# A change to a kernel

A Trainium2 kernel in raw Bass. Each change is traced through the code before it is run; then its result is given, and at the end why.

## The inputs

From the reference program:

~~~python
D_MODEL = 1024
BATCH = 1
SEQ = 2048
DEPTH = 1
SSM_HEADS = 16
SSM_HEAD_DIM = 64
SSM_INNER = SSM_HEADS * SSM_HEAD_DIM
SSM_GROUPS = 4
SSM_HEADS_PER_GROUP = SSM_HEADS // SSM_GROUPS
SSM_STATE = 128
SSM_CONV = 4
SSM_CHUNK = 128
SSM_CONV_DIM = SSM_INNER + 2 * SSM_GROUPS * SSM_STATE
ATTN_HEAD_DIM = 64
ATTN_SLOTS = 8
ATTN_PATTERNS = ((128, 1), (512, 4), (2048, 16))
ATTN_GROUPS = len(ATTN_PATTERNS)
ATTN_Q_WIDTH = ATTN_GROUPS * ATTN_SLOTS * ATTN_HEAD_DIM
ATTN_KV_WIDTH = ATTN_SLOTS * ATTN_HEAD_DIM
ATTN_BLOCK = 128
SC_WIDTH = 512
SC_CONV = 3
N_BRANCH = 3
NORM_EPS = 1e-6
SPLITS = (
    SSM_INNER,
    SSM_CONV_DIM,
    SSM_HEADS,
    ATTN_Q_WIDTH,
    ATTN_KV_WIDTH,
    ATTN_KV_WIDTH,
    ATTN_KV_WIDTH,
    SC_WIDTH,
    SC_WIDTH,
    SC_WIDTH,
    SC_WIDTH,
    N_BRANCH * D_MODEL,
)
IN_WIDTH = sum(SPLITS)
SPLIT_OFFSETS = tuple(int(o) for o in np.cumsum(SPLITS)[:-1])
kernel_name = "hybrid_ssd_dilated_attn_shortconv"
def setup_inputs(seed: int = 0) -> dict:
    key = jax.random.key(seed)
    ks = jax.random.split(key, 16)
    def nrm(k, shape, scale):
        return jax.random.normal(k, shape, jnp.float32) * scale
    x = nrm(ks[0], (BATCH, SEQ, D_MODEL), 1.0)
    norm_pre = 1.0 + nrm(ks[1], (DEPTH, D_MODEL), 0.05)
    norm_post = 1.0 + nrm(ks[2], (DEPTH, D_MODEL), 0.05)
    w_in = nrm(ks[3], (DEPTH, D_MODEL, IN_WIDTH), D_MODEL ** -0.5)
    ssm_conv_w = nrm(ks[4], (DEPTH, SSM_CONV, SSM_CONV_DIM), SSM_CONV ** -0.5)
    ssm_conv_b = nrm(ks[5], (DEPTH, SSM_CONV_DIM), 0.01)
    dt0 = jnp.exp(jax.random.uniform(ks[6], (DEPTH, SSM_HEADS), jnp.float32,
                                     math.log(1e-3), math.log(1e-1)))
    dt_bias = dt0 + jnp.log(-jnp.expm1(-dt0))
    a_log = jnp.log(jax.random.uniform(ks[7], (DEPTH, SSM_HEADS), jnp.float32, 1.0, 16.0))
    d_skip = 1.0 + nrm(ks[8], (DEPTH, SSM_HEADS), 0.05)
    ssm_norm = 1.0 + nrm(ks[9], (DEPTH, SSM_INNER), 0.05)
    sc_conv_w = nrm(ks[10], (DEPTH, SC_CONV, SC_WIDTH), SC_CONV ** -0.5)
    p_ssm = nrm(ks[11], (DEPTH, SSM_INNER, D_MODEL), SSM_INNER ** -0.5)
    p_attn = nrm(ks[12], (DEPTH, ATTN_KV_WIDTH, D_MODEL), ATTN_KV_WIDTH ** -0.5)
    p_sc = nrm(ks[13], (DEPTH, SC_WIDTH, D_MODEL), SC_WIDTH ** -0.5)
    w_out = nrm(ks[14], (DEPTH, D_MODEL, D_MODEL), D_MODEL ** -0.5)
    return {"x": x, "norm_pre": norm_pre, "norm_post": norm_post, "w_in": w_in,
            "ssm_conv_w": ssm_conv_w, "ssm_conv_b": ssm_conv_b, "dt_bias": dt_bias,
            "a_log": a_log, "d_skip": d_skip, "ssm_norm": ssm_norm, "sc_conv_w": sc_conv_w,
            "p_ssm": p_ssm, "p_attn": p_attn, "p_sc": p_sc, "w_out": w_out}
def setup_inputs(seed=0):
    import zlib
    import numpy as np
    out = dict(_drawn_inputs(seed))
    spreads = {}
    factors = {'ssm_conv_b': 6.037, 'd_skip': 9.164}
    for name, (base, spread) in spreads.items():
        noise = np.random.default_rng([zlib.crc32(name.encode()), seed]).standard_normal(out[name].shape)
        drawn = base * np.exp(spread * noise) if base else spread * noise
        out[name] = __import__('jax').numpy.asarray(drawn.astype(out[name].dtype))
    for name, factor in factors.items():
        out[name] = (out[name] * factor).astype(out[name].dtype)
    return out
~~~

## The kernel

This version passes the check below. Parts that the changes do not touch are left out, as marked.

~~~python
import itertools
from contextlib import ExitStack
import concourse.bass as bass
from concourse import mybir
F32 = mybir.dt.float32
F32R = mybir.dt.float32r
ALU = mybir.AluOpType
ACT = mybir.ActivationFunctionType
P = 128
SEQ, DM = 2048, 1024
KC = DM // P
TILES = SEQ // P
BANK = 512
SPANS = SEQ // BANK
HEADS, HDIM, GROUPS, STATE = 16, 64, 4, 128
SSM = HEADS * HDIM
HALF = SEQ // 2
GW = SSM // GROUPS
SLOTS, PATTERNS = 8, ((128, 1), (512, 4), (2048, 16))
KV = SLOTS * HDIM
PAIR = 2 * HDIM
OUT_W = HDIM + 1
SC = 512
# ... lines 24 to 31 left out
C_U = C_G + KV
C_B, C_C, C_GSC = C_U + SC, C_U + 2 * SC, C_U + 3 * SC
C_MERGE = C_U + 4 * SC
IN_W = C_MERGE + 3 * DM
# ... lines 36 to 52 left out
        return [self.sem(f"{name}{i}") for i in range(n)]
def wait_alone(eng, sem, value, carrier):
    eng.wait_ge(sem, value)
# ... lines 56 to 62 stand in the diff
B11, B21, B12, B22 = range(4)
PAD = 4
def columns(u):
    kind, i, _ = SETS[u]
    if kind == "sc":
        f = i // 2 * P
        return (C_B + f, C_GSC + f) if i % 2 else (C_U + f, C_C + f)
    first = {"z": C_Z, "xbc": C_XBC, "q": C_Q, "kv": C_Q + 3 * KV, "g": C_G, "gates": C_MERGE}[kind]
    return first + 2 * P * i, first + 2 * P * i + P
def stage_slots(u):
# ... lines 73 to 75 left out
    if kind == "sc":
# ... lines 77 to 80 left out
def stores_before(u, slot):
    return before(u, lambda x: stage_slots(x).get(slot, 0))
def posted_by_act(u):
    return {"z": 2, "g": 2, "q": 2, "xbc": 2, "sc": SETS[u][1] % 2, "kv": 0, "gates": 0}[SETS[u][0]]
def posted_by_dve(u):
    return {"z": 0, "g": 0, "q": 2, "xbc": 2, "sc": 2, "kv": 0, "gates": 0}[SETS[u][0]]
# ... lines 87 to 92 left out
def padded(kind):
    return kind in ("q", "xbc", "sc")
def projection_stage(nc, w, d, kept, wt, v, v_all, ident, eps, spare):
    BPREP, TSTEP, DT, CHAIN = 1, 9, (41, 44), 46
    with ExitStack() as stack:
        s = Scope(nc, stack)
        cleared, cleared_sems = s.cleared_sem, lambda name, n: [s.cleared_sem(f"{name}{i}") for i in range(n)]
        inner = s.sb("p_ops", [P, 2, 2, 4, BANK], F32R)
        raw_b = s.sb("p_rawb", [P, 2, KC, P])
        sums = s.sb("p_sums", [P, 4, BANK])
        stage = s.sb("p_stage", [P, 4, HALF])
# ... lines 104 to 113 left out
        raw = [wt["raw"][:, 0], wt["raw"][:, 1], raw_b[:, 0], raw_b[:, 1]]
        w_hi, w_lo = wt["w_hi"], wt["w_lo"]
# ... lines 116 to 141 left out
        raw_loaded = cleared_sems("p_raw_loaded", 4)
        sums_made, first_hi, hi_made, w_made, prod = (
# ... lines 144 to 168 left out
        def wait_stage(eng, u, slot):
            n = stores_before(u, slot)
            if n:
                eng.wait_ge(stored[slot], 16 * n)
# ... lines 173 to 182 left out
        with nc.Block() as block:
            @block.sync
            def _(sp):
                def load_raw(u):
                    for m, col in enumerate(columns(u)):
                        slot = u % 2 * 2 + m
                        sp.dma_start(raw[slot], w["w_in"][0, :, col:col + P].rearrange("(c p) n -> p c n", p=P)
                                     ).then_inc(raw_loaded[slot], 16)
                def store_set(u):
                    kind, i, half = SETS[u]
                    tokens = slice(half * HALF, (half + 1) * HALF)
                    if kind == "q":
                        for part in range(2):
                            for m in range(2):
                                tile, slot = 2 * i + m, 2 * part + m
# ... lines 198 to 203 left out
                                for sl in range(2):
                                    to = d["qs"][tile, sl, part * HDIM:(part + 1) * HDIM].rearrange("p (r m) -> p r m", r=r)
                                    sp.dma_start(to[:, :, half * n:(half + 1) * n], stage[sl * HDIM:(sl + 1) * HDIM, slot
                                                                                          ].rearrange("p (r m) -> p r m", r=r)
                                                 ).then_inc(stored[slot], 16)
# ... lines 209 to 212 left out
                    else:
                        for m in range(2):
# ... lines 215 to 218 left out
                            slot = u % 2 * 2 + m
                            sp.dma_start(d[kind][2 * i + m, :, tokens], stage[:, slot]).then_inc(stored[slot], 16)
                def load_x(n):
                    sp.dma_start(x_tile(n), w["x"][0, n * P:(n + 1) * P, :]).then_inc(x_loaded[n], 16)
                def load_first(m):
                    sp.dma_start(raw[m], w["w_in"][0, :, columns(0)[m]:columns(0)[m] + P].rearrange("(c p) n -> p c n", p=P)
                                 ).then_inc(raw_loaded[m], 16)
# ... lines 226 to 235 left out
                for u in range(NSETS):
                    if u + 2 < NSETS:
                        sp.wait_ge(w_made, PRODUCTS * (u + 1))
# ... lines 239 to 244 left out
                    if BPREP - 1 <= u < BPREP + 7:
# ... lines 246 to 248 left out
                        sp.dma_start(work[:, :DM], w["x"][0, (8 + j) * P:(9 + j) * P, :]).then_inc(bx_loaded, 16)
# ... lines 250 to 256 left out
                    if TSTEP - 1 <= u < TSTEP + 4:
# ... lines 258 to 260 left out
                        else:
                            sp.wait_ge(tb_made, 4 * c)
                            sp.dma_start(d["t"][:, :, (c - 1) * BANK:c * BANK].rearrange("b p t -> p b t"),
                                         work[:, :4 * BANK].rearrange("p (b t) -> p b t", b=4)).then_inc(tb_stored, 16)
                        if c < 4:
                            if c:
                                sp.wait_ge(tb_stored, 16 * c)
                            sp.dma_start(work[:, :4 * BANK].rearrange("p (b t) -> p b t", b=4),
                                         d["h"][:, :, c * BANK:(c + 1) * BANK].rearrange("b p t -> p b t")
                                         ).then_inc(tb_loaded, 16)
                    if u == 1:
                        sp.dma_start(dt_raw[:], w["w_in"][0, :, C_DT:C_DT + HEADS].rearrange("(c p) n -> p c n", p=P)
# ... lines 273 to 287 left out
                    if u == TURN - 2:
                        sp.wait_ge(dt_turned, 1)
                        sp.dma_start(work[:, :4 * BANK], d["h"][B11]).then_inc(op_loaded[0], 16)
# ... lines 291 to 299 left out
                    if u == NSETS - 2:
                        last = TURN + sum(n for _, n in SECOND_HALF[:4])
                        for slot in range(4):
                            sp.wait_ge(stored[slot], 16 * stores_before(last, slot))
                        sp.wait_ge(post_made, before(last, posted_by_dve))
                        sp.dma_start(work[:, :SEQ].rearrange("p (b t) -> p b t", t=P), d["xbc"][:, :, :P].rearrange("b p t -> p b t")
# ... lines 306 to 312 stand in the diff
                sp.dma_start(op_flat(1, 1).bitcast(F32), d["h"][B12]).then_inc(b12_loaded, 16)
                store_set(NSETS - 1)
                for slot in range(4):
                    sp.wait_ge(stored[slot], 16 * stores_before(NSETS, slot))
# ... lines 317 to 319 left out
            def _(pool):
# ... lines 321 to 326 left out
                def lo(u, k):
                    pool.wait_ge(hi_made, PRODUCTS * (u - 1) + k + 1)
                    tt(w_lo[:, k], weight(u, k), w_hi[:, k], ALU.subtract).then_inc(w_made, 1)
                def add_sums(u):
                    a11, a12, a21, a22 = (raw[u % 2 * 2 + m][:, 4 * k:4 * k + 4].rearrange("p c n -> p (c n)")
# ... lines 332 to 334 left out
                    tt(sums[:, 1], sums[:, 0], a11, ALU.subtract).then_inc(sums_made, 1)
                    tt(sums[:, 2], a21, a11, ALU.subtract).then_inc(sums_made, 1)
                    pool.wait_ge(sums_made, 4 * u + 2)
                    tt(sums[:, 3], a12, sums[:, 1], ALU.subtract).then_inc(sums_made, 1)
                def first_set():
                    a11, a12, a21, a22 = (raw[m][:, 4 * k:4 * k + 4].rearrange("p c n -> p (c n)")
                                          for m in range(2) for k in range(2))
                    def split(k):
                        pool.tensor_copy(w_hi[:, k], weight(0, k)).then_inc(first_hi, 1)
                        pool.wait_ge(first_hi, k + 1)
                        tt(w_lo[:, k], weight(0, k), w_hi[:, k], ALU.subtract).then_inc(w_made, 1)
                    pool.wait_ge(raw_loaded[0], 16)
                    split(0)
                    pool.wait_ge(raw_loaded[1], 16)
                    tt(sums[:, 0], a21, a22, ALU.add).then_inc(sums_made, 1)
                    pool.wait_ge(sums_made, 1)
                    tt(sums[:, 1], sums[:, 0], a11, ALU.subtract).then_inc(sums_made, 1)
# ... lines 352 to 354 left out
                    tt(sums[:, 2], a21, a11, ALU.subtract).then_inc(sums_made, 1)
# ... lines 356 to 358 left out
                    tt(sums[:, 3], a12, sums[:, 1], ALU.subtract).then_inc(sums_made, 1)
# ... lines 360 to 363 left out
                    tt(op_flat(5, 1), b_raw[B22], op_flat(5, 0), ALU.subtract).then_inc(op_ready[5], 1)
# ... lines 365 to 371 left out
                for u in range(1, NSETS):
                    for m in range(2):
                        pool.wait_ge(raw_loaded[u % 2 * 2 + m], 16 * (u // 2 + 1))
                    if u > 1:
                        pool.wait_ge(hi_made, PRODUCTS * (u - 1))
                    pool.wait_ge(w_made, PRODUCTS * u - 1)
# ... lines 378 to 382 left out
                tt(flat_lo, raw[1].rearrange("p c n -> p (c n)"), flat_hi, ALU.subtract).then_inc(unit_made, 1)
                pool.wait_ge(unit_made, 1)
            @block.tensor
            def _(pe):
# ... lines 387 to 411 left out
                for u in range(NSETS):
                    half = SETS[u][2]
                    for k in range(PRODUCTS):
                        bank = acc[:, bank_of[k]]
                        if u in (0, TURN):
                            pe.wait_ge(op_ready[k], half + 1)
                        if u == 0 and k == 1:
                            pe.wait_ge(ev_act, 12)
                        pe.wait_ge(w_made, PRODUCTS * u + k + 1)
# ... lines 421 to 448 left out
                        if k == 2 and u - 1 in DT:
                            pe.wait_ge(dt_taken, half + 1)
# ... lines 451 to 465 left out
            def _(act):
# ... lines 467 to 478 left out
                def split_op(k, of):
                    act.activation(op_flat(k, 0), of, ACT.Copy).then_inc(op_hi[k], 1)
# ... lines 481 to 497 left out
                for c in range(4):
                    act.wait_ge(t_made, c + 5)
                    act.activation(ops[1][:, 0, c], acc[:, CV + c], ACT.Copy).then_inc(t2_hi, 1)
                split_op(2, b_raw[B11])
                split_op(4, b_raw[B21])
                def product_one(u):
# ... lines 504 to 506 left out
                    act.activation(p1 if u else p1_first, acc[:, X], ACT.Copy).then_inc(p1_made, 1)
                def split_weight(u, k):
# ... lines 509 to 511 left out
                    else:
                        act.wait_ge(raw_loaded[u % 2 * 2 + weight_of[k][1]], 16 * (u // 2 + 1))
                    act.activation(w_hi[:, k], weight(u, k), ACT.Copy).then_inc(hi_made, 1)
                def finish(u, m):
                    kind, i, half = SETS[u]
# ... lines 517 to 520 left out
                    elif kind == "q":
# ... lines 522 to 524 left out
                        act.activation(stage[:, m].bitcast(F32R).rearrange("p (r m) -> p r m", r=r),
                                       body[m].rearrange("p (m r) -> p r m", r=r), ACT.Copy).then_inc(posted, 1)
# ... lines 527 to 537 left out
                for u in range(NSETS):
                    late = u and SETS[u - 1][0] == "xbc"
                    product_one(u)
                    for k in range(PRODUCTS):
# ... lines 542 to 564 left out
                        if k == 0 and u - 1 in DT:
                            half = SETS[u][2]
                            act.wait_ge(dt_prod, half + 1)
# ... lines 568 to 588 left out
                act.activation(op_flat(1, 0), op_flat(1, 1).bitcast(F32), ACT.Copy).then_inc(b12_hi, 1)
                act.wait_ge(unit_loaded, 32)
                act.wait_ge(prod, PRODUCTS * NSETS - 1)
                act.activation(w_hi[:].rearrange("p k n -> p (k n)")[:, 2 * DM:3 * DM], raw[1].rearrange("p c n -> p (c n)"),
                               ACT.Copy).then_inc(unit_hi, 1)
# ... lines 594 to 596 left out
            def _(dve):
# ... lines 598 to 605 left out
                def lo_of(k, of, use):
                    dve.wait_ge(op_hi[k], use)
                    tt(op_flat(k, 1), of, op_flat(k, 0).bitcast(F32), ALU.subtract).then_inc(op_ready[k], 1)
# ... lines 609 to 614 left out
                for c in range(1, KC, 2):
                    ts(stage_flat[:, c * BANK:(c + 1) * BANK], acc[:, c], w_pre[:, c:c + 1], None, ALU.mult).then_inc(ev_dve, 1)
# ... lines 617 to 621 left out
                part = lambda b, c: b_raw[b][:, c * BANK:(c + 1) * BANK]
                for c in range(4):
                    stt(part(B11, c), acc[:, c], w_pre[:, c:c + 1], part(B11, c), ALU.mult, ALU.subtract).then_inc(t_made, 1)
# ... lines 625 to 630 left out
                tt(op_flat(1, 1), t2_raw, op_flat(1, 0).bitcast(F32), ALU.subtract).then_inc(op_ready[1], 1)
                dve.wait_ge(ev_act, 12)
                tt(b_raw[B12], b_raw[B12], b_raw[B22], ALU.subtract).then_inc(t_made, 1)
# ... lines 634 to 637 left out
                tt(b_raw[B21], b_raw[B21], t2_raw, ALU.subtract).then_inc(t_made, 1)
                def convolve(u, m, taps):
                    kind, i, half = SETS[u]
# ... lines 641 to 658 left out
                def finish(u):
                    kind, i, half = SETS[u]
                    done = before(u, posted_by_dve)
                    if kind == "q":
                        for m in range(2):
# ... lines 664 to 666 left out
                            tt(stage[:, 2 + m].bitcast(F32R).rearrange("p (r m) -> p r m", r=r),
                               body[m].rearrange("p (m r) -> p r m", r=r), stage[:, m].rearrange("p (r m) -> p r m", r=r),
                               ALU.subtract).then_inc(post_made, 1)
# ... lines 670 to 697 left out
                for u in range(NSETS):
                    kind, i, half = SETS[u]
# ... lines 700 to 707 left out
                    if TSTEP <= u < TSTEP + 4:
                        c = u - TSTEP
                        part = lambda b: work[:, b * BANK:(b + 1) * BANK]
                        dve.wait_ge(tb_loaded, 16 * (c + 1))
                        tt(part(B11), part(B12), part(B11), ALU.subtract).then_inc(tb_made, 1)
                        tt(part(B12), part(B12), part(B22), ALU.subtract).then_inc(tb_made, 1)
                        dve.wait_ge(tb_made, 4 * c + 2)
                        tt(part(B22), part(B22), part(B11), ALU.subtract).then_inc(tb_made, 1)
                        dve.wait_ge(tb_made, 4 * c + 3)
                        tt(part(B21), part(B21), part(B22), ALU.subtract).then_inc(tb_made, 1)
# ... lines 718 to 771 left out
                    if u - 1 in DT:
                        dve.wait_ge(dt_turned, half + 1)
# ... lines 774 to 780 left out
                        dve.wait_ge(dt_made, 2 * half + 1)
# ... lines 782 to 785 left out
                    if u == CHAIN:
# ... lines 787 to 801 left out
                        stt(v["a"].rearrange("p (c h) -> p c h", h=HEADS), v["dt"].rearrange("p (c h) -> p c h", h=HEADS), -1.0,
                            alog_b[:].unsqueeze(1).to_broadcast([P, TILES, HEADS]), ALU.mult, ALU.mult).then_inc(chain_dve, 1)
# ... lines 804 to 811 left out
                    if kind == "xbc":
                        convolve(u, 0, (3, 2))
                    if u == NSETS - 1:
                        dve.wait_ge(b12_hi, 1)
                        tt(op_flat(1, 1), op_flat(1, 1).bitcast(F32), op_flat(1, 0).bitcast(F32), ALU.subtract
                           ).then_inc(b12_made, 1)
                    if u == CHAIN + 1:
# ... lines 819 to 821 left out
                        tt(t0, ps_last, v["cs"], ALU.subtract).then_inc(chain_dve, 1)
# ... lines 823 to 826 left out
                dve.wait_ge(b12_made, 1)
        s.clear()
def load_keys(sp, d, k_raw, pair, sl, loaded):
# ... lines 830 to 836 stand in the diff
    dt, cs, ecs, elast, wdec, tri, dskip = (v[n] for n in ("dt", "cs", "ecs", "elast", "wdec", "tri", "dskip"))
    with ExitStack() as stack:
        s = Scope(nc, stack)
# ... lines 840 to 846 left out
        xdt = s.sb("s_xdt", [P, SSM + HDIM])
# ... lines 848 to 852 left out
        g_out = raw[:, 1].rearrange("p (a c) n -> p a (c n)", a=2)
# ... lines 854 to 856 left out
        acc = s.ps("s_acc", [P, BANK])
# ... lines 858 to 866 left out
        stored, carried = s.sem("s_stored"), s.sem("s_carried")
        raw_loaded, w_hi_made, g_stored = s.sem("s_raw_loaded"), s.sem("s_whi_r"), s.sems("s_g_stored", 2)
# ... lines 869 to 878 left out
        w_made = s.sem("s_w_made")
        item_made = s.sem("s_item_made")
        item_taken = s.sem("s_item_taken")
        def heads(ap):
            return ap.rearrange("p (h q) -> p h q", q=HDIM)
        def spread(ap, n, width=HDIM):
            return ap.unsqueeze(2).to_broadcast([P, n, width])
        with nc.Block() as block:
            @block.sync
            def _(sp):
                def load_chunk(c, k, first=False):
                    at = bass.ds(c * P, P)
                    if not first:
                        sp.dma_start(xbc_t[:, k], d["xbc"][:, :, at].rearrange("b p t -> p b t")).then_inc(loaded[k], 16)
                    sp.dma_start(z_t[:, k], d["z"][:, :, at].rearrange("b p t -> p b t")).then_inc(z_loaded[k], 16)
                def load_sums(c, k):
                    sp.dma_start(sums[k].rearrange("p h l -> p (h l)"), d["cs"][bass.ds(c, 1)].rearrange(
# ... lines 896 to 906 stand in the diff
                    for k in range(2):
                        c = 2 * i + k
                        if last and k:
                            sp.wait_ge(y_made, 4 * c + 8)
                            sp.dma_start(wt["work"][:, 0], d["kv"][SLOTS // 2]).then_inc(first["v"], 16)
                            sp.wait_ge(z_transposed, c + 1)
                            sp.dma_start(spare[:, :SEQ].bitcast(F32), d["qs"][0, 0]).then_inc(first["q0"], 16)
                        if not (last and k):
                            sp.wait_ge(y_made, 4 * c + 8)
# ... lines 916 to 935 stand in the diff
                with sp.Fori(0, PAIRS - 1) as i:
                    chunks(i, False)
                chunks(PAIRS - 1, True)
                sp.wait_ge(stored, 16 * TILES + 16)
                for j in range(2):
                    sp.wait_ge(g_stored[j], 16 * UNITS + 16)
# ... lines 942 to 949 stand in the diff
                def chunks(i, last):
                    for k in range(2):
                        c = 2 * i + k
                        at = bass.ds(c * HEADS, HEADS)
                        wait_alone(pool, x_tok_ready, c + 1, carried)
                        pool.tensor_tensor(heads(xdt[:, :SSM]), heads(x_tok[:]), spread(dt[:, at], HEADS), ALU.mult
                                           ).then_inc(xdt_ready, 1)
                        wait_alone(pool, state_made, c + 1, carried)
                        pool.tensor_tensor(heads(sdec[:]), heads(state[:]), spread(elast[:, at], HEADS), ALU.mult
                                           ).then_inc(sdec_ready, 1)
                        wait_alone(pool, update_made, c + 1, carried)
                        pool.tensor_tensor(heads(xdec[:]), heads(x_tok[:]), spread(wdec[:, at], HEADS), ALU.mult
                                           ).then_inc(xdec_ready, 1)
# ... lines 963 to 973 stand in the diff
                with pool.Fori(0, PAIRS - 1) as i:
                    chunks(i, False)
                chunks(PAIRS - 1, True)
            @block.tensor
            def _(pe):
                pe.sem_inc(y_made, 8)
                pe.sem_inc(update_made, 1)
                pe.sem_inc(item_made, 4)
                flat_y = ps_y[:].rearrange("p b a q -> p b (a q)")
                with pe.Fori(0, PAIRS) as i:
                    for k in range(2):
# ... lines 985 to 995 stand in the diff
                                pe.matmul(acc[:], w_hi[:, slot, b], hi, start=b == 0, stop=False)
                                pe.matmul(acc[:], w_hi[:, slot, b], lo, start=False, stop=False)
                                last = pe.matmul(acc[:], w_lo[:, slot, b], hi, start=False, stop=b == KC - 1)
                            if part == 1:
                                last.then_inc(item_made, 1)
                        def group(g):
                            pe.wait_ge(mix_made, 4 * c + g + 3)
                            pe.wait_ge(y_taken, 4 * c + g + 1)
                            for j in range(4):
                                at = slice(j * HDIM, (j + 2) * HDIM)
                                pe.matmul(flat_y[:, g % 2, at], mix[:, g % 2, j], xdt[:, g * GW + j * HDIM:
                                          g * GW + (j + 2) * HDIM], start=True, stop=True)
# ... lines 1008 to 1018 left out
                        for g in range(GROUPS):
                            last = pe.matmul(ps_m[:, BANK + g * P:BANK + (g + 1) * P], b_t[:, g], c_t[:, g],
                                             start=True, stop=True)
                        last.then_inc(cb_ready, 1)
                        gates(0)
# ... lines 1024 to 1027 left out
                        last.then_inc(z_transposed, 1)
                        pe.wait_ge(xdt_ready, c + 1)
                        pe.wait_ge(state_made, c + 1)
# ... lines 1031 to 1040 stand in the diff
                        for g in range(GROUPS):
# ... lines 1042 to 1049 stand in the diff
                            last = pe.transpose(ps_m[:, b * P:(b + 1) * P], yn[:, b * P:(b + 1) * P], ident[:])
                        last.then_inc(out_made, 1)
            @block.scalar
            def _(act):
                act.sem_inc(decay_made, 2)
                act.sem_inc(fall_made, 4)
                act.sem_inc(out_taken, 1)
# ... lines 1057 to 1063 stand in the diff
                    if g == 0:
                        act.wait_ge(sums_loaded[k], 16 * use + 16)
                    act.wait_ge(mix_made, 4 * c + g + 1)
                    for j in range(4):
                        last = act.activation(fall[:, g % 2, j], sums[k][:, 4 * g + j], ACT.Relu,
                                              bias=cs[:, bass.ds(c * HEADS + 4 * g + j, 1)], scale=-1.0)
# ... lines 1070 to 1075 left out
                    decay(c, g)
                def chunks(i, last_pair):
                    for k in range(2):
# ... lines 1079 to 1085 stand in the diff
                        act.activation(x_tok[:], ps_x[:], ACT.Copy).then_inc(x_tok_ready, 1)
                        act.wait_ge(b_transposed, c + 1)
                        act.wait_ge(update_made, c + 1)
# ... lines 1089 to 1098 stand in the diff
                            last = act.activation(yn[:, at], yg[:, at], ACT.Square, accum_out=ss[:, g:g + 1])
                        last.then_inc(squared, 1)
                        act.wait_ge(squared, c + 1)
# ... lines 1102 to 1108 stand in the diff
                                       ).then_inc(out_taken, 1)
                falls(0, 0, 0, 0)
                with act.Fori(0, PAIRS - 1) as i:
                    chunks(i, False)
                chunks(PAIRS - 1, True)
            @block.vector
            def _(dve):
                dve.sem_inc(mix_made, 2)
# ... lines 1117 to 1124 stand in the diff
                    for k in range(2):
                        c = 2 * i + k
                        dve.wait_ge(cb_ready, c + 1)
                        tt(cbm[:], ps_m[:, BANK:].rearrange("p (g l) -> p g l", l=P),
# ... lines 1129 to 1135 left out
                        def take(g):
                            at = slice(g * GW, (g + 1) * GW)
                            dve.wait_ge(y_made, 4 * c + g + 9)
                            tt(heads(y[:, at]), heads(ps_y[:, g % 2, 1]), spread(ecs[:, bass.ds(c * HEADS + 4 * g, 4)], 4),
# ... lines 1140 to 1166 left out
def load_first_block(sp, w, d, raw, y_lo, loaded):
    for c in range(8):
        sp.dma_start(y_lo[c].bitcast(F32), d["y_ssm"][c, :, :HALF]).then_inc(loaded, 16)
    for p, at, n in (("p_ssm", 0, 8), ("p_sc", 8, 4)):
        sp.dma_start(raw[:, at:at + n], w[p][0, :, :P].rearrange("(c p) n -> p c n", p=P)).then_inc(loaded, 16)
# ... lines 1172 to 1175 left out
def attention_stage(nc, w, d, ident, raw, y_lo, work, spare, first, split, att_all, handed, att_stored):
    NB, PAIRS = TILES, SLOTS // 2
# ... lines 1178 to 1192 left out
    with ExitStack() as stack:
# ... lines 1194 to 1250 left out
        def evacuate_v(eng, parity, copy, which):
# ... lines 1252 to 1255 left out
            copy(v_tok[:, g, quarter * 4:quarter * 4 + 4].rearrange("p b (s q) -> p b s q", q=OUT_W)[:, :, :, :HDIM],
                 ps_t[:, turn_of["v", *which] % 4].rearrange("p b (s q) -> p b s q", q=HDIM)).then_inc(t_taken[parity], 1)
# ... lines 1258 to 1261 left out
        def split_hi(act, unit, sl):
            act.wait_ge(k_loaded, 32 * unit + 32)
            act.wait_ge(s_made, NS + NS // 2 * (unit - 1))
            act.activation(k_hi[:, sl], k_raw, ACT.Copy).then_inc(k_hi_made, 1)
        def split_first_hi(act, n):
            if n == 0:
                act.wait_ge(k_loaded, 32)
            act.activation(k_hi[:, 0, quarter(n)], k_raw[:, quarter(n)], ACT.Copy).then_inc(k_hi_made, 1)
# ... lines 1270 to 1273 left out
        def split_lo(pool, unit, sl):
            pool.wait_ge(k_hi_made, unit + FIRST)
            pool.tensor_tensor(k_lo[:, sl], k_raw, k_hi[:, sl].bitcast(F32), ALU.subtract).then_inc(k_made, 1)
# ... lines 1277 to 1284 left out
        with nc.Block() as block:
            @block.sync
            def _(sp):
# ... lines 1288 to 1308 left out
                for i in range(PAIRS):
                    load_k(i, 1, 2 * i + 1)
                    load_q(i, 1, 2 * i + 1, 0)
                    if i + 1 < PAIRS:
                        sp.wait_ge(v_turned, NV * i + NV)
                        sp.dma_start(v_t, d["kv"][5 + i]).then_inc(v_loaded, 16)
# ... lines 1315 to 1322 left out
                sp.wait_ge(stored[0], 16 * stores[0] * (PAIRS + 1))
            @block.gpsimd
            def _(pool):
# ... lines 1326 to 1346 left out
                pool.wait_ge(handed["w_hi"], 1)
                pool.tensor_tensor(next_w_lo, raw[:, :FIRST_W], next_w_hi.bitcast(F32), ALU.subtract).then_inc(handed["w"], 1)
# ... lines 1349 to 1430 left out
            def _(act):
# ... lines 1432 to 1438 left out
                for j in range(ALL + 2):
# ... lines 1440 to 1452 left out
                    if j == ALL - 20:
                        act.wait_ge(next_loaded, 160)
                        act.wait_ge(s_made, NS + NS // 2 * (2 * PAIRS - 1))
                        copy(next_w_hi, raw[:, :FIRST_W]).then_inc(handed["w_hi"], 1)
                    if j in y_at:
                        c = y_at[j]
                        act.wait_ge(s_made, scored(2 * PAIRS, c * HALF // SEQ))
# ... lines 1460 to 1502 left out
def merge_branches_stage(nc, w, d, ident, raw, y_lo_of_ssd, work, spare, split_keys, att_all, total_odd, handed,
                         att_stored, stored, out_ahead):
    NM, UNITS, LATE, FULL, SECOND, AHEAD, SSM_N = DM // P, 20, 4, 8, 12, 3, 8
    with ExitStack() as stack:
# ... lines 1507 to 1509 left out
        w_hi, w_lo = (x[:].rearrange("p k (c n) -> p k c n", n=P) for x in split_keys)
# ... lines 1511 to 1529 left out
        partial_loaded, raw_loaded = s.sems("b_partial_loaded", 2), s.sems("b_raw_loaded", 2)
        w_hi_made, w_made, y_hi_made, y0_made = (handed[n] for n in ("w_hi", "w", "y_hi", "y0"))
# ... lines 1532 to 1558 left out
        with nc.Block() as block:
            @block.sync
            def _(sp):
                def load_weights(first, u, branches=None):
                    m = u - (0 if first == 0 else LATE if first < SECOND else SECOND)
                    for br, (_, p, at, n) in enumerate(BRANCHES):
                        if branches is not None and br not in branches:
                            continue
                        if chunks_of(first).start <= at < chunks_of(first).stop:
                            sp.wait_ge(w_made, LATE if first == LATE else LATE + 2 + br if branches is not None else u)
# ... lines 1569 to 1658 left out
            def _(pool):
# ... lines 1660 to 1662 left out
                def split(u, k, at):
                    if at.start == 0:
                        first = slice(0, SSM_N)
                        pool.wait_ge(w_first_hi, whole_unit(u) + 1 if isinstance(u, int) else u - 3)
                        tt(w_lo[:, k, first], raw[:, first], w_hi[:, k, first].bitcast(F32), ALU.subtract
                           ).then_inc(w_first_made, 1)
                        at = slice(SSM_N, at.stop)
                    pool.wait_ge(w_hi_made, u + 1)
                    tt(w_lo[:, k, at], raw_of(u if at.start == 12 else 0, at), w_hi[:, k, at].bitcast(F32), ALU.subtract
                       ).then_inc(w_made, 1)
# ... lines 1673 to 1695 left out
            def _(act):
# ... lines 1697 to 1712 left out
                def split(u, k, at, raw_at):
                    if isinstance(u, int) and LATE <= u < FULL:
                        act.wait_ge(late_loaded[u - LATE], 16)
                    else:
                        act.wait_ge(raw_loaded[0], raw_at[0])
                    v = u - 2
                    if not isinstance(u, int) or v >= FULL:
                        act.wait_ge(acc_made[2], v - FULL + 1)
                    elif v >= LATE:
                        act.wait_ge(acc_made[v % 2], v // 2 + 3)
                    elif v >= 0:
                        act.wait_ge(acc_made[1], v + 1)
                    if at.start == 0:
                        first = slice(0, SSM_N)
                        copy(w_hi[:, k, first], raw[:, first]).then_inc(w_first_hi, 1)
                        act.wait_ge(raw_loaded[1], raw_at[1])
                        at = slice(SSM_N, at.stop)
                    copy(w_hi[:, k, at], raw_of(u if at.start == 12 else 0, at)).then_inc(w_hi_made, 1)
                def weights_of_windows(pair):
# ... lines 1732 to 1734 left out
                    for g in (1, 2):
                        for a in range(SLOTS // 2):
                            for h in range(2):
                                part = att[:, 1, g, a, h * OUT_W:h * OUT_W + HDIM]
                                last = act.activation(part, part, ACT.Copy, scale=ex[:, 1, g, 2 * a + h:2 * a + h + 1])
                    last.then_inc(share_made, 1)
                def gates(u, use):
                    for lane, _ in use:
                        n = use_of(lane, u)
                        act.wait_ge(gate_loaded[lane], 16 * n + 16)
                        act.activation(gate[:, lane], gate[:, lane], ACT.Sigmoid).then_inc(gate_made[lane], 1)
# ... lines 1746 to 1916 left out
def output_stage(nc, w, d, out, eps, raw, y_lo, work, spare, split, att_all, total_stored, out_ahead):
    with ExitStack() as stack:
        s = Scope(nc, stack)
        w_hi = [split[c // 4][:].rearrange("p k (c n) -> p (k c) n", n=DM)[:, c % 4] for c in range(KC)]
        w_lo = y_lo
# ... lines 1922 to 1934 left out
        w_hi_made, w_made = s.sem("o_whi_r"), s.sem("o_w_made")
# ... lines 1936 to 2045 left out
def build(nc, w, out):
# ... lines 2047 to 2056 left out
    with ExitStack() as stack:
# ... lines 2058 to 2065 left out
            wt = {"raw": k.sb("raw", [P, 2, KC, P]), "w_hi": k.sb("w_hi", [P, PRODUCTS, BANK], F32R),
                  "w_lo": k.sb("w_lo", [P, PRODUCTS, BANK], F32R), "work": work}
# ... lines 2068 to 2074 left out
        with ExitStack() as inner:
            k = Scope(nc, inner)
            raw = k.sb("b_raw", [P, 16, P])
            y_lo = k.sb("b_ylo_ssd", [P, 8, HALF], F32R)
            y_lo = [y_lo[:, c] for c in range(8)]
            split = [k.sb("key_hi", [P, 2, SEQ], F32R), k.sb("key_lo", [P, 2, SEQ], F32R)]
# ... lines 2081 to 2101 left out
~~~

## The check

Each version is built for the chip and then run in the instruction-level simulator with its race detector on. The run must end, and the outputs must be finite and agree with the reference within bounds. A version can fail by a data race, a semaphore race, a deadlock, NaN or inf, wrong values, a read of memory that it has not written, or a refusal by the build. The simulator fills memory that was never written with NaN and refuses most reads of bytes that still belong to an earlier tile.

## Change 1, to the kernel above

~~~diff
--- before.py
+++ after.py
@@ -56,7 +56,8 @@
     eng.sem_inc(carrier, 1)
 PRODUCTS = SUMS = 7
 FIRST_HALF = (("gates", 12), ("kv", 4), ("g", 2), ("q", 6), ("xbc", 8), ("sc", 8), ("z", 4))
-SECOND_HALF = (("z", 4), ("q", 6), ("xbc", 8), ("sc", 8), ("g", 2), ("kv", 4))
+SECOND_HALF = (("z", 4), ("q", 6), ("xbc", 8), ("sc", 8), ("gates", 4), ("g", 2), ("kv", 4))
+GATES_AHEAD = 2 * dict(SECOND_HALF)["gates"]
 SETS = [(kind, i, half) for half, kinds in enumerate((FIRST_HALF, SECOND_HALF)) for kind, n in kinds for i in range(n)]
 NSETS = len(SETS)
 TURN = sum(n for _, n in FIRST_HALF)
@@ -306,7 +307,7 @@
                                      ).then_inc(chunk_loaded, 16)
                 sp.wait_ge(w_made, PRODUCTS * (NSETS - 1))
                 for slot in range(2):
-                    col = C_MERGE + (1 - slot) * P
+                    col = C_MERGE + (GATES_AHEAD + 1 - slot) * P
                     sp.dma_start(raw[slot], w["w_in"][0, :, col:col + P].rearrange("(c p) n -> p c n", p=P)
                                  ).then_inc(unit_loaded, 16)
                 sp.wait_ge(prod, PRODUCTS * (NSETS - 1) + 2)
@@ -830,7 +831,7 @@
     for half in range(2):
         sp.dma_start(k_raw[HDIM * half:HDIM * (half + 1)], d["kv"][pair, HDIM * sl:HDIM * (sl + 1)]).then_inc(loaded, 16)
 def ssd_gates_stage(nc, w, d, h, wt, v, ident, eps, spare, first):
-    PAIRS, UNITS, ITEMS = TILES // 2, 3 * DM // P, 6
+    PAIRS, UNITS, ITEMS = TILES // 2, 3 * DM // P - GATES_AHEAD, 4
     raw = wt["raw"]
     w_hi, w_lo = (wt[n][:].rearrange("p k n -> p (k n)")[:, :3 * DM].rearrange("p (s c n) -> p s c n", s=3, c=KC)
                   for n in ("w_hi", "w_lo"))
@@ -896,11 +897,11 @@
                         "o h l -> o (h l)").to_broadcast([P, HEADS * P])).then_inc(sums_loaded[k], 16)
                 def load_unit(u):
                     sp.wait_ge(w_made, u)
-                    sp.dma_start(raw[:, 0], w["w_in"][0, :, bass.ds(C_MERGE + P * u, P)].rearrange(
+                    sp.dma_start(raw[:, 0], w["w_in"][0, :, bass.ds(C_MERGE + P * GATES_AHEAD + P * u, P)].rearrange(
                         "(c p) n -> p c n", p=P)).then_inc(raw_loaded, 16)
                 def store_item(i, j):
                     sp.wait_ge(item_taken, ITEMS * i + j + 2)
-                    sp.dma_start(d["gates"][bass.ds(3 * i + j // 2, 1), :, HALF + j % 2 * BANK:HALF + (j % 2 + 1) * BANK
+                    sp.dma_start(d["gates"][bass.ds(GATES_AHEAD + 2 * i + j // 2, 1), :, HALF + j % 2 * BANK:HALF + (j % 2 + 1) * BANK
                                             ].rearrange("o p t -> p (o t)"), g_out[:, j % 2]
                                  ).then_inc(g_stored[j % 2], 16)
                 def chunks(i, last):
@@ -916,20 +917,19 @@
                             load_chunk(c + 1, 1 - k)
                             sp.wait_ge(fall_made, 4 * c + 4)
                             load_sums(c + 1, 1 - k)
-                            load_unit(3 * i + 2 + k)
-                        store_item(i, 3 * k)
-                        store_item(i, 3 * k + 1)
-                        if k and not last:
-                            load_unit(3 * i + 4)
+                        if not last:
+                            load_unit(c + 2)
+                        store_item(i, 2 * k)
                         if last and k:
                             sp.wait_ge(y_made, 4 * c + 12)
                             load_keys(sp, d, wt["work"][:, 1], 0, 0, first["k"])
                             sp.wait_ge(fall_made, 4 * c + 8)
                             sp.dma_start(spare[:, SEQ:].bitcast(F32), d["qs"][4, 0]).then_inc(first["q1"], 16)
-                        store_item(i, 3 * k + 2)
+                        store_item(i, 2 * k + 1)
                         sp.wait_ge(out_taken, c + 2)
                         sp.dma_start(d["y_ssm"][:, :, bass.ds(c * P, P)].rearrange("b p t -> p b t"), y_out[:]
                                      ).then_inc(stored, 16)
+                sp.sem_inc(raw_loaded, 16)
                 load_sums(0, 0)
                 load_chunk(0, 0, first=True)
                 sp.dma_start(norm_b[:], w["ssm_norm"][0:1, :].to_broadcast([P, SSM])).then_inc(norm_loaded, 16)
@@ -942,8 +942,8 @@
             @block.gpsimd
             def _(pool):
                 def split(u, slot):
-                    pool.wait_ge(raw_loaded, 16 * u - 16)
-                    wait_alone(pool, item_made, 2 * u, carried)
+                    pool.wait_ge(raw_loaded, 16 * u)
+                    wait_alone(pool, item_made, 2 * u + 2, carried)
                     pool.tensor_copy(w_hi[:, slot], raw[:, 0]).then_inc(w_hi_made, 1)
                     pool.wait_ge(w_hi_made, u)
                     pool.tensor_tensor(w_lo[:, slot], raw[:, 0], w_hi[:, slot], ALU.subtract).then_inc(w_made, 1)
@@ -963,11 +963,8 @@
                         pool.wait_ge(gated, c + 1)
                         pool.tensor_tensor(heads(xd[:]), heads(x_tok[:]), spread(dskip[:], HEADS), ALU.mult
                                            ).then_inc(xd_made, 1)
-                        if k == 0:
-                            split(3 * i + 2, 1)
-                        elif not last:
-                            split(3 * i + 3, 2)
-                            split(3 * i + 4, 0)
+                        if not (last and k):
+                            split(c + 1, 2 * k)
                 pool.sem_inc(xd_made, 1)
                 pool.memset(xdt[:, SSM:], 0.0)
                 pool.memset(state[:], 0.0).then_inc(state_made, 1)
@@ -985,11 +982,11 @@
                         c = 2 * i + k
                         b_t, c_t = xbc_t[:, k, 8:12], xbc_t[:, k, 12:16]
                         def gates(half):
-                            j, part = 3 * k + half // 2, half % 2
-                            slot = (j // 2 + 2) % 3
+                            j, part = 2 * k + half // 2, half % 2
+                            slot = 2 - 2 * k
                             if part == 0:
                                 if j % 2 == 0:
-                                    pe.wait_ge(w_made, 3 * i + j // 2 + 1)
+                                    pe.wait_ge(w_made, c + 1)
                                 pe.wait_ge(item_taken, ITEMS * i + j + 1)
                             for b in range(4 * part, 4 * part + 4):
                                 hi, lo = (h[:, 2 * (j % 2) + b // 4, q, b % 4] for q in range(2))
@@ -1031,10 +1028,8 @@
                         group(0)
                         gates(1)
                         group(1)
-                        gates(2)
                         group(2)
                         group(3)
-                        gates(3)
                         pe.wait_ge(b_tok_ready, c + 1)
                         pe.wait_ge(xdec_ready, c + 1)
                         pe.wait_ge(cbm_ready, c + 1)
@@ -1042,8 +1037,8 @@
                             last = pe.matmul(ps_m[:, g * GW:(g + 1) * GW], b_tok[:, g * P:(g + 1) * P],
                                              xdec[:, g * GW:(g + 1) * GW], start=True, stop=True)
                         last.then_inc(update_made, 1)
-                        gates(4)
-                        gates(5)
+                        gates(2)
+                        gates(3)
                         pe.wait_ge(yn_made, c + 1)
                         pe.wait_ge(state_made, c + 2)
                         for b in range(KC):
@@ -1057,7 +1052,6 @@
                 act.sem_inc(stored, 16)
                 act.sem_inc(item_taken, 1)
                 act.sem_inc(loaded[0], 16)
-                act.activation(w_hi[:, 0], raw[:, 0], ACT.Copy).then_inc(w_hi_made, 1)
                 for j in range(2):
                     act.sem_inc(g_stored[j], 16)
                 def falls(c, k, use, g):
@@ -1079,7 +1073,7 @@
                         c = 2 * i + k
                         def take_item(j):
                             act.wait_ge(item_made, ITEMS * i + j + 5)
-                            act.wait_ge(g_stored[j % 2], 48 * i + 16 * (j // 2) + 16)
+                            act.wait_ge(g_stored[j % 2], 32 * i + 16 * (j // 2) + 16)
                             act.activation(g_out[:, j % 2], acc[:], ACT.Copy).then_inc(item_taken, 1)
                         act.wait_ge(x_transposed, c + 1)
                         act.wait_ge(xd_made, c + 1)
@@ -1089,10 +1083,9 @@
                         act.activation(b_tok[:], ps_m[:, :BANK], ACT.Copy).then_inc(b_tok_ready, 1)
                         decay(c, 0)
                         decays(c, k, i, 1)
-                        take_item(3 * k)
                         decays(c, k, i, 2)
                         decays(c, k, i, 3)
-                        take_item(3 * k + 1)
+                        take_item(2 * k)
                         act.wait_ge(gated, c + 2)
                         for g in range(GROUPS):
                             at = slice(g * GW, (g + 1) * GW)
@@ -1102,7 +1095,7 @@
                         act.activation(std[:], ss[:], ACT.Sqrt, bias=eps[:], scale=1.0 / GW).then_inc(std_made, 1)
                         if not (last_pair and k):
                             falls(c + 1, 1 - k, i + k, 0)
-                        take_item(3 * k + 2)
+                        take_item(2 * k + 1)
                         act.wait_ge(out_made, c + 1)
                         act.wait_ge(stored, 16 * c + 16)
                         act.activation(y_out[:], ps_m[:].rearrange("p (b t) -> p b t", t=P), ACT.Copy
@@ -1117,8 +1110,6 @@
                 dve.sem_inc(y_taken, 2)
                 dve.sem_inc(gated, 1)
                 dve.sem_inc(w_made, 1)
-                dve.wait_ge(w_hi_made, 1)
-                dve.tensor_tensor(w_lo[:, 0], raw[:, 0], w_hi[:, 0].bitcast(F32), ALU.subtract).then_inc(w_made, 1)
                 dve.wait_ge(norm_loaded, 16)
                 tt, stt = dve.tensor_tensor, dve.scalar_tensor_tensor
                 with dve.Fori(0, PAIRS) as i:
~~~

### Trace

1. The hunks in order.
- `SECOND_HALF` gains `("gates", 4)` after `sc`, and `GATES_AHEAD` = 8 is new. `NSETS` goes from 44+32 to 44+36 = 80.
- The end of the projection loads units `GATES_AHEAD + 1 - slot` into `raw[0]` and `raw[1]`.
- `UNITS` becomes 24-8 = 16 and `ITEMS` becomes 4.
- `load_unit` and `store_item` are offset by 8 tiles, with 2 units per pair.
- SP loads `c + 2`, stores two items per chunk, and adds `sp.sem_inc(raw_loaded, 16)`.
- Pool `split` has new waits, with one split per chunk into slot `2 * k`.
- PE runs `gates(0..3)` per chunk with slot `2 - 2 * k`; `gates(4)` and `gates(5)` are gone.
- ACT loses its first `w_hi` copy, takes two items per chunk, and counts 32 per pair on `g_stored`.
- DVE loses the first `w_lo` subtraction and its `w_made` increment, but keeps `dve.sem_inc(w_made, 1)`.

2. Do fixed set indices in the projection break? `TURN` is still 12+4+2+6+8+8+4 = 44, so `DT = (41, 44)`, `CHAIN = 46`, `TSTEP` and `BPREP` name the same sets. `last = TURN + sum(n for _, n in SECOND_HALF[:4])` is still 44+26 = 70, because gates is the fifth entry. The early `xbc` load now starts at u = 78 and waits for the same stores. Four extra sets keep the parity of `g` and `kv`, so their raw and stage slots do not move.

3. Do the new sets name the right columns and tiles? Set 70 is `("gates", 0, 1)`: its columns are `C_MERGE` and `C_MERGE + P`, stored to `d["gates"][2 * i + m, :, tokens]` with tokens 1024..2047. Sets 70..73 cover tiles 0..7, exactly `GATES_AHEAD`. The step from `sc` to a set with no posting is new. The code that fills `stage` for gates and finishes `sc` is left out, so nothing is concluded from it; the counts go through `before(u, ...)` and adapt.

4. Preloaded weights. `col = C_MERGE + (GATES_AHEAD + 1 - slot) * P` puts unit 1 (tile 9) in `raw[0]` and unit 0 (tile 8) in `raw[1]`. ACT's `w_hi[...][:, 2 * DM:3 * DM]` and Pool's `flat_lo` place unit 0 in slot 2. With k = 0, PE's slot is `2 - 2 * k` = 2, which matches. Raw slots 0 and 1 were read by set 78, covered by `PRODUCTS * (NSETS - 1)`.

5. Slots of later units. In chunk c = 0, `split(1, 0)` fills slot 0, and chunk 1 reads slot 0. In chunk 1, `split(2, 2)` fills slot 2, read by chunk 2. At c = 14, `split(15, 0)` runs; c = 15 runs none. Unit u reuses the slot of u-2, whose items leave `item_made` at 4+2(u-1) = 2u+2, the new wait. For u = 1 that is 4, the PE's seed. For u = 8 it is 18, after units 0..6. The overwrite is ordered.

6. Raw buffer. `split(1)` waits `raw_loaded` 16, now SP's seed; the data arrived under `act.wait_ge(unit_loaded, 32)` in the earlier stage. `load_unit(2)` waits `w_made` 2, after `split(1)` has read `raw[:, 0]`. `split(2)` waits 32. The last load is at c = 13 for unit 15, making 16+16*14 = 240 = 16*15. `w_hi_made` reaches u on `split(u)` without ACT's removed increment, so `pool.wait_ge(w_hi_made, u)` fits.

7. Items and stores. The item index is 4i+j. PE waits `item_taken` 4i+j+1, ACT waits `item_made` 4i+j+5, and the store waits `item_taken` 4i+j+2; the seeds 1 and 4 fit. Each `g_out` half has had 2i + j//2 stores, hence 32i + 16(j//2) + 16. The final wait is 16*16+16 = 272, with 16 stores per half. The top tile is 8+14+1 = 23, in bounds.

8. Deadlock? PE's `gates(2)` needs `take_item(2 * k)`, which follows ACT's `decays(..., 3)`. Those need the mixes of groups 0 and 1, and PE issues all groups before `gates(2)`. SP's `load_unit(c + 2)` waits for Pool's split in chunk c, which needs `x_tok` of chunk c, `update_made` and `gated` of chunk c-1, and a raw load from chunk c-1. SP's later stores in chunk c are not needed for that. No cycle appears in the printed lines.

9. Who increments `w_made`, and in what order? DVE does `sem_inc(w_made, 1)` at its start; Pool adds one per split. PE at c = 0 does `pe.wait_ge(w_made, 1)`. Before the change, Pool's first increment was in `split(2)`, behind `raw_loaded` 16, behind `load_unit(2)`'s `sp.wait_ge(w_made, 2)`, so both DVE increments came first.

Now `split(1)` waits on other engines only for `raw_loaded` 16 (SP's seed) and `item_made` 4 (PE's seed). Could earlier Pool waits order it behind DVE? `x_tok_ready` 1 comes from ACT, which waits `x_transposed` and `xd_made`; ACT's `falls(0, 0, 0, 0)` waits `mix_made` 1, which is an earlier DVE increment. `state_made` 1 is Pool's own memset and `update_made` 1 is PE's seed. `gated` 1 is DVE's `sem_inc(gated, 1)`, which stands directly before `sem_inc(w_made, 1)`, so observing it does not imply the next one. The Trainium skill states that engines have separate instruction streams and synchronize only through semaphores (big-picture page).

10. Is Pool's increment ordered after PE's wait instead? PE's `gates(0)` in chunk 0 follows the cb matmuls, and `split(1)` waits for no item of chunk 0. Thus PE's `w_made >= 1` can be met by DVE's seed or by Pool's `split(1)`, two unordered increments from two engines. The value read would be harmless, since slot 2 was filled in the earlier stage, but the wait is ambiguous. PE's transposes before `gates(0)` are partly left out; a wait there on later DVE work could close this, but no printed line does.

11. Weighing. Slots, counts, tiles and end waits agree. The remaining fault is the seed of `w_made` left on DVE while the removal of the ACT and DVE split made Pool's first increment independent of it. The detector would be expected to report a semaphore race on `w_made`; should it accept this, the version would likely pass. The forecast is a semaphore race, with moderate confidence.

Verdict before the run: it fails with a semaphore race (chance of passing: 42 in 100).

### Result

The version failed with a semaphore race.

~~~text
SemaphoreRace: Pool (I-15556) increments semaphore 144:s_w_made from 1 to 2 and is not ordered after PE (I-25210)'s wait for it >= 1, which can be met by DVE (I-16444) (incremented it to 1) and also by this update: on hardware the wait may pass after either.
~~~

## Trying a fix

Steps 9 and 10 found this fault: Pool I-15556 is the `w_made` increment of `split(1)`, PE I-25210 the wait in `gates(0)` for at least 1, DVE I-16444 the seed. The repair must order Pool's increment behind the seed.

~~~diff
--- before.py
+++ after.py
@@ -974,4 +974,5 @@
             @block.tensor
             def _(pe):
+                pe.sem_inc(w_made, 1)
                 pe.sem_inc(y_made, 8)
                 pe.sem_inc(update_made, 1)
@@ -1110,5 +1111,4 @@
                 dve.sem_inc(y_taken, 2)
                 dve.sem_inc(gated, 1)
-                dve.sem_inc(w_made, 1)
                 dve.wait_ge(norm_loaded, 16)
                 tt, stt = dve.tensor_tensor, dve.scalar_tensor_tensor
~~~

PE now seeds `w_made` before it seeds `item_made`, and `split(1)` waits for `item_made` 4, so Pool's increment follows the seed that PE's wait counts. Later splits stay in Pool's order, and the total is still 1 + 15 = 16. SP's wait for 2 still precedes the load that `split(2)` needs. The remaining risk is a second fault in the left-out projection or chunk code; a pass is likely. Chance of passing: 83 in 100.

The patched version passed the check.

The run confirms that the message is gone and the version passes in the simulator; it was not run on a chip. The patch cures the ambiguity: Pool's increment follows PE's seed through `item_made`, and no overlap or part of the change is given up. The cause's "must order Pool's increment behind the seed" is too strong: ordering it after PE's wait would also do. DVE's seed placed before its `gated` seed, which Pool awaits, is another place.

## Why change 1 failed

An increment that a wait did not count is safe when ordered after the wait, or after the increments it counted. Before the change the second held: Pool's first increment needed `load_unit(2)`, and so both of DVE's.

By the printed code only the checker objects: unit 0 lies in slot 2 from the earlier stage, and `w_made` at c + 1 always implies at least c Pool splits, whichever engine counts first. So the patch restores the order of the increments and changes no value that the printed code reads; the failing version was not run on a chip either.

The trace in hindsight. The forecast was right, and steps 9 and 10 decided it. The counts recheck: 80 sets, 16 units, `item_made` 2u + 2, 240 on `raw_loaded`, 272 on `g_stored`, top tile 23. Step 3 left the filling of `stage` unjudged, and step 4's place for `flat_lo`, step 8's claim about mixes and step 10's doubt about a later wait on DVE rested partly on left-out lines. The result settles step 10's doubt: nothing ordered Pool's update after PE's wait, nor, by the rule above, after DVE's seed, as a wait of PE on later DVE work, passed on through `x_tok_ready`, would have done. The pass of the patched version supports, in the simulator, steps 2 to 8 on values and progress.

To carry over. When a change removes an increment or replaces a load by a seed, recheck every wait whose increments it had ordered, on other semaphores too (here a seed on `raw_loaded` exposed `w_made`): which engines' increments can reach its value, and what orders the second one after the first, as in both passing versions, or after the wait.
